# A change to a kernel

A Trainium2 kernel in Tile. Each change is traced through the code before it is run; then its result is given, and at the end why.

## The inputs

From the reference program:

~~~python
D_MODEL = 1024
BATCH = 1
SEQ = 512
DEPTH = 2
GRID_W = 64
CTX_LEN = 256
N_MIXERS = 2
N_HEADS = 16
HEAD_DIM = D_MODEL // N_HEADS
D_FF = 2816
CONV_WIDTH = 31
WIN_R = 8
WIN_C = 16
N_MOD = 9
N_CONV_LAYERS = (DEPTH + 1) // 2
N_NA_LAYERS = DEPTH // 2
RMS_EPS = 1e-6
LN_EPS = 1e-5
MASK_VALUE = -1e30
kernel_name = 'hybrid_conformer_natten_dit_trunk'
_drawn_inputs = setup_inputs
def setup_inputs(seed: int = 0) -> dict:
    key = jax.random.key(seed)
    ks = iter(jax.random.split(key, 32))
    def nrm(shape, scale):
        return jax.random.normal(next(ks), shape, jnp.float32) * scale
    D, F = D_MODEL, D_FF
    return {
        'x': nrm((BATCH, SEQ, D), 1.0),
        'c': nrm((BATCH, D), 1.0),
        'ctx': nrm((BATCH, CTX_LEN, D), 1.0),
        'c_ctx': nrm((D,), 1.0),
        'mod_w': nrm((DEPTH, D, N_MOD * D), 0.5 * D ** -0.5),
        'mod_b': nrm((DEPTH, N_MOD * D), 0.02),
        'norm_g': 1.0 + nrm((DEPTH, 3, D), 0.05),
        'ffn_w_gate': nrm((DEPTH, 2, D, F), D ** -0.5),
        'ffn_w_up': nrm((DEPTH, 2, D, F), D ** -0.5),
        'ffn_w_down': nrm((DEPTH, 2, F, D), F ** -0.5),
        'conv_w_pw1': nrm((N_CONV_LAYERS, D, 2 * D), D ** -0.5),
        'conv_b_pw1': nrm((N_CONV_LAYERS, 2 * D), 0.02),
        'conv_w_dw': nrm((N_CONV_LAYERS, CONV_WIDTH, D), CONV_WIDTH ** -0.5),
        'conv_b_dw': nrm((N_CONV_LAYERS, D), 0.02),
        'conv_ln_g': 1.0 + nrm((N_CONV_LAYERS, D), 0.05),
        'conv_ln_b': nrm((N_CONV_LAYERS, D), 0.02),
        'conv_w_pw2': nrm((N_CONV_LAYERS, D, D), D ** -0.5),
        'conv_b_pw2': nrm((N_CONV_LAYERS, D), 0.02),
        'na_w_qkv': nrm((N_NA_LAYERS, D, 3 * D), D ** -0.5),
        'na_b_qkv': nrm((N_NA_LAYERS, 3 * D), 0.02),
        'na_rpb': nrm((N_NA_LAYERS, N_HEADS, 2 * WIN_R - 1, 2 * WIN_C - 1), 0.1),
        'na_w_o': nrm((N_NA_LAYERS, D, D), D ** -0.5),
        'na_b_o': nrm((N_NA_LAYERS, D), 0.02),
        'final_g': 1.0 + nrm((D,), 0.05),
    }
def setup_inputs(seed=0):
    import zlib
    import numpy as np
    out = dict(_drawn_inputs(seed))
    spreads = {}
    factors = {'norm_g': 3.039,
     'conv_b_pw1': 8.0,
     'conv_b_dw': 7.992,
     'conv_ln_g': 5.219,
     'conv_ln_b': 8.0,
     'conv_b_pw2': 8.0,
     'na_b_qkv': 8.0,
     'na_rpb': 8.0,
     'na_b_o': 8.0}
    for name, (base, spread) in spreads.items():
        noise = np.random.default_rng([zlib.crc32(name.encode()), seed]).standard_normal(out[name].shape)
        drawn = base * np.exp(spread * noise) if base else spread * noise
        out[name] = jnp.asarray(drawn.astype(out[name].dtype))
    for name, factor in factors.items():
        out[name] = (out[name] * factor).astype(out[name].dtype)
    return out
~~~

## The kernel

This version passes the check below. Parts that the changes do not touch are left out, as marked.

~~~python
from contextlib import ExitStack
import numpy as np
import concourse.bass as bass
import concourse.tile as tile
from concourse import mybir
from concourse.masks import make_identity
# ... lines 7 to 12 stand in the diff
P = 128
D = 1024
NC = 8
FF = 2816
NF = FF // P
TL, TC = 512, 256
# ... lines 19 to 30 stand in the diff
PAR = {}
for _name, _n in (("c", 16), ("mod_b", 144), ("norm_g", 48), ("b_pw1", 16), ("w_dw", 8 * TAPS),
                  ("b_dw", 8), ("ln_g", 8), ("ln_b", 8), ("b_pw2", 8), ("b_qk", 16), ("b_o", 8),
                  ("final_g", 8), ("mask", 96)):
    PAR[_name] = (_off, _n)
    _off += _n
NPAR = _off
@with_exitstack
def tile_trunk(ctx: ExitStack, tc, xin, cb, par, modp, modv, gu, dn, pw1, pw2, wqk, wv, wo, bv, rpb, out):
    nc = tc.nc
    const = ctx.enter_context(tc.tile_pool(name="const", bufs=1))
    main = ctx.enter_context(tc.tile_pool(name="main", bufs=8))
    psum = ctx.enter_context(tc.tile_pool(name="psum", bufs=8, space=bass.MemoryType.PSUM))
    def ps():
        return psum.tile([P, 512], F32, tag="ps", name="ps")
    def tmp(w=T):
        return main.tile([P, T], F32, tag="t", name="t", bufs=5)[:, :w]
    parts = const.tile([P, NPAR], F32, name="parts")
    nc.sync.dma_start(parts, par)
    def pv(name, i=0, n=None):
        o, k = PAR[name]
        return parts[:, o + i:o + i + (k if n is None else n)]
    ident = const.tile([P, P], F32, name="ident")
# ... lines 54 to 67 stand in the diff
        hi = main.tile([P, 1024], F32R, tag="whi", name="whi", bufs=3)
        lo = main.tile([P, 1024], F32R, tag="wlo", name="wlo", bufs=3)
        nc.scalar.activation(hi[:, :cols], raw[:, :cols], AF.Copy)
        nc.vector.tensor_tensor(lo[:, :cols], raw[:, :cols], hi[:, :cols].bitcast(F32), ALU.subtract)
        return hi, lo
    def split(hi, lo, src):
        nc.scalar.activation(hi, src, AF.Copy)
        nc.vector.tensor_tensor(lo, src, hi.bitcast(F32), ALU.subtract)
    def mm3(po, w, acts, o, n, first=True, last=True):
        whi, wlo = w
        k = len(acts)
        for i, (ah, al) in enumerate(acts):
            s = slice(i * P, (i + 1) * P)
            nc.tensor.matmul(po, lhsT=whi[:, s], rhs=ah[:, o:o + n], start=first and i == 0, stop=False)
# ... lines 82 to 89 stand in the diff
        mods[l, n] = t
        return t
    def derived(l, n):
        t = const.tile([P, 2, NC], F32, tag=f"dv{l}_{n}", name=f"dv{l}_{n}")
        return t
    derv = {}
    def both(ap):
        return ap.rearrange("p (s c) -> p s c", s=1).broadcast_to([P, 2, NC])
    def finish_mod(l, n, bias=None):
        t = mods[l, n]
        nc.vector.tensor_tensor(t, t, both(pv("mod_b", (l * 9 + n) * 8, 8)), ALU.add)
        if n % 3 == 1:
            d = derv[l, n] = derived(l, n)
            nc.vector.scalar_tensor_tensor(d, t, 1.0, both(pv("norm_g", (l * 3 + n // 3) * 8, 8)), ALU.add, ALU.mult)
        elif n in (2, 8):
            d = derv[l, n] = derived(l, n)
            nc.vector.tensor_scalar(d, t, 0.5, None, ALU.mult)
# ... lines 107 to 149 stand in the diff
                f = f0 + j
                wg = load(gu[idx, f, 0])
# ... lines 152 to 198 stand in the diff
        nc.sync.dma_start(sbc, cb.partition_broadcast(P))
        nc.scalar.activation(sbc, sbc, AF.Silu)
        todo = list(units)
        def step(k):
            for _ in range(k):
# ... lines 204 to 210 stand in the diff
                m = mods[l, n]
                for s in range(2):
                    junk = pool.tile([P, 1024], F32, tag="junk", name="junk", bufs=1)
                    nc.vector.scalar_tensor_tensor(junk, raw, 1.0, sbc[:, s, :], ALU.mult, ALU.mult,
                                                   accum_out=m[:, s, c:c + 1])
                if c == NC - 1:
                    finish_mod(l, n)
# ... lines 218 to 283 stand in the diff
        def taps_dve(c, u):
            for k in range(TAPS):
                w = pv("w_dw", c * TAPS + k, 1)
                for o, n, uo in SP:
                    yo = y[c][:, o:o + n]
                    if k == 0:
                        nc.vector.tensor_scalar(yo, u[:, uo:uo + n], w, pv("b_dw", c, 1), ALU.mult, ALU.add)
                    else:
                        nc.vector.scalar_tensor_tensor(yo, u[:, uo + k:uo + k + n], w, yo, ALU.mult, ALU.add)
        def u_split(u):
            uh = cv.tile([P, UW], F32R, tag="uh", name="uh", bufs=2)
            ul = cv.tile([P, UW], F32R, tag="ul", name="ul", bufs=2)
            split(uh, ul, u)
            return uh, ul
        def taps_pe(c, uhl):
            uh, ul = uhl
            pos = [ps()[:, :n] for o, n, uo in SP]
            for k in range(TAPS):
                i = c * TAPS + k
                dh = cv.tile([P, P], F32R, tag="dh", name="dh", bufs=4)
                dl = cv.tile([P, P], F32R, tag="dl", name="dl", bufs=4)
                nc.scalar.activation(dh, ident, AF.Copy, scale=pv("w_dw", i, 1))
                nc.scalar.activation(dl, ident, AF.Copy, scale=wlo_t[:, i:i + 1])
                for (o, n, uo), po in zip(SP, pos):
                    a = slice(uo + k, uo + k + n)
                    nc.tensor.matmul(po, lhsT=dh, rhs=uh[:, a], start=k == 0, stop=False)
                    nc.tensor.matmul(po, lhsT=dh, rhs=ul[:, a], start=False, stop=False)
                    nc.tensor.matmul(po, lhsT=dl, rhs=uh[:, a], start=False, stop=k == TAPS - 1)
# ... lines 312 to 345 stand in the diff
                nc.scalar.activation(yo, yo, AF.Silu, bias=pv("ln_b", c, 1), scale=pv("ln_g", c, 1))
# ... lines 347 to 352 stand in the diff
                pd = ps()[:, :n]
                mm3(pd, w, z, o, n)
                t = tmp(n)
                nc.scalar.activation(t, pd, AF.Identity, bias=derv[0, 5][:, s, d:d + 1], scale=mods[0, 5][:, s, d:d + 1])
                xo = x[d][:, o:o + n]
                if s == 0:
                    q = tmp(n)
                    nc.vector.tensor_tensor(q.rearrange("p (g r c) -> p r g c", g=8, r=8),
                                            xo.rearrange("p (r g c) -> p r g c", g=8, r=8),
                                            t.rearrange("p (r g c) -> p r g c", g=8, r=8), ALU.add)
# ... lines 363 to 392 stand in the diff
        for i in range(2):
            row = []
            for a in range(2):
                pair = tuple(at.tile([P, TL], F32R, tag=f"q{i}{a}{b}", name=f"q{i}{a}{b}") for b in range(2))
                zr = slice(64, 128) if a == 0 else slice(0, 64)
                for t in pair:
                    nc.vector.tensor_scalar(t[zr], x[0][zr, :TL], 0.0, None, ALU.mult)
                row.append(pair)
            qsets.append(row)
        MV = (0, 1, 1, 2)
# ... lines 403 to 428 stand in the diff
                whi, wlo = load(wv[vh, kp])
                for i in range(6):
                    ts = slice(i * P, (i + 1) * P)
                    for j in range(2):
                        hh, hl = h[2 * kp + j]
                        cs = slice(j * 512, (j + 1) * 512)
                        st, sp = kp == 0 and j == 0, kp == 3 and j == 1
                        nc.tensor.matmul(pvs[i], lhsT=hh[:, ts], rhs=whi[:, cs], start=st, stop=False)
                        nc.tensor.matmul(pvs[i], lhsT=hh[:, ts], rhs=wlo[:, cs], start=False, stop=False)
                        nc.tensor.matmul(pvs[i], lhsT=hl[:, ts], rhs=whi[:, cs], start=False, stop=sp)
            bvt = tmp(512)
            nc.sync.dma_start(bvt, bv[vh].partition_broadcast(P))
            vt = [at.tile([P, 512], F32, tag=f"v{i}", name=f"v{i}") for i in range(6)]
            for i in range(6):
                nc.vector.tensor_tensor(vt[i], pvs[i], bvt, ALU.add)
            vs = [at.tile([P, 512], F32, tag=f"vs{i}", name=f"vs{i}") for i in range(3)]
            for i in range(3):
                nc.gpsimd.dma_start(vs[i][0:64], vt[i][64:128])
                nc.gpsimd.dma_start(vs[i][64:128], vt[i + 1][0:64])
            return [(vt[0], vt[1]), (vs[0], vs[1]), (vs[1], vs[2]), (vt[2], vt[3])], (vt[4], vt[5])
        def pair_bias(hp):
            b = at.tile([P, 2, RPB_SPAN], F32, tag="bias", name="bias", bufs=2)
            for g2 in range(2):
                for r in range(8):
                    p0 = g2 * 64 + r * 8
# ... lines 454 to 516 stand in the diff
            mm3(pd, w, oh, 0, TL)
# ... lines 518 to 533 stand in the diff
    return np.ascontiguousarray(w.reshape(k // P, P, m // P, P).transpose(2, 1, 0, 3)).reshape(m // P, P, k)
def _cols(v):
    return np.asarray(v).reshape(-1, P).T
def _mask():
    m = np.zeros((P, 3, 32), np.float32)
    for v, n in ((0, 0), (1, 1), (2, 3)):
        cs = min(max(n * 16 - 8, 0), 32)
        for p in range(P):
            qc = 16 * n + 8 * (p // 64) + p % 8
            qs = min(max(qc - 8, 0), 48)
            for kk in range(32):
# ... lines 545 to 547 left out
def _layout(i):
    i = {k: np.asarray(v) for k, v in i.items()}
    g = {}
    xs = np.concatenate([i["x"][0].T, i["ctx"][0].T], axis=1)
    g["xin"] = xs.reshape(NC, P, T)
    g["cb"] = np.stack([i["c"][0], i["c_ctx"]])
    mb = i["mod_b"].reshape(-1)
    g["par"] = np.concatenate([
        np.stack([_cols(i["c"][0]), _cols(i["c_ctx"])], axis=-1).reshape(P, 16),
        _cols(mb), _cols(i["norm_g"]), _cols(i["conv_b_pw1"][0]),
        i["conv_w_dw"][0].reshape(TAPS, NC, P).transpose(2, 1, 0).reshape(P, NC * TAPS),
# ... lines 559 to 566 stand in the diff
    w1 = i["conv_w_pw1"][0]
    g["pw1"] = np.stack([_tiles(w1[:, :D]), _tiles(w1[:, D:])], axis=1).reshape(16, P, D)
    g["pw2"] = _tiles(i["conv_w_pw2"][0])
    wq = i["na_w_qkv"][0]
    g["wqk"] = np.stack([_tiles(wq[:, :D]), _tiles(wq[:, D:2 * D])], axis=1).reshape(16, P, D)
    g["wv"] = wq[:, 2 * D:].reshape(4, 2, P, 2, 512).transpose(3, 0, 2, 1, 4).reshape(2, 4, P, 1024)
    g["wo"] = _tiles(i["na_w_o"][0])
    g["bv"] = i["na_b_qkv"][0][2 * D:].reshape(2, 512)
    rp = np.pad(i["na_rpb"][0], ((0, 0), (0, 0), (16, 16))).reshape(HEADS, -1)
    g["rpb"] = np.stack([np.pad(rp, ((0, 0), (k, 0)))[:, :rp.shape[1]] for k in range(8)])
    return {k: np.ascontiguousarray(v) for k, v in g.items()}
_INS = ["xin", "cb", "par", "modp", "modv", "gu", "dn", "pw1", "pw2", "wqk", "wv", "wo", "bv", "rpb"]
def kernel(**inputs):
# ... lines 580 to 585 left out
    for name in _INS:
        arrays[f"in_{name}"] = g[name]
        args.append(nc.dram_tensor(f"in_{name}", g[name].shape, F32, kind="ExternalInput").ap())
    args.append(nc.dram_tensor("out_0", (NC, P, TL), F32, kind="ExternalOutput").ap())
# ... lines 590 to 594 left out
~~~

## The check

Each version is built for the chip and then run in the instruction-level simulator with its race detector on. The run must end, and the outputs must be finite and agree with the reference within bounds. A version can fail by a data race, a semaphore race, a deadlock, NaN or inf, wrong values, a read of memory that it has not written, or a refusal by the build. The simulator fills memory that was never written with NaN and refuses most reads of bytes that still belong to an earlier tile. Tile gives a tile its slot at its first write; tiles of one tag take their slots in the order in which the code first writes them, while other ready work may be reordered; a deadlock over slots is found when the kernel is built. The race detector takes semaphore waits and drains, with what follows from them, as order. Queue order serves between TensorE's matmuls and transposes, except in the row-tile case below; on another engine it does not order a compute instruction's write after an earlier compute instruction's read, whatever the distance. It also counts as data races, when nothing orders them, two engines on one PSUM bank and 32-partition quadrant, reads included; two matmuls from different row tiles of one tiling mode into one bank and quadrant; and two Pool instructions in which different Q7 cores both read or both write the same 16 partitions, the cores being counted from each operand's start partition. A wait on an engine's compute instruction covers its earlier compute instructions. Most reads of SBUF or PSUM bytes last written under another tensor's name are refused, padding included.

## Change 1, to the kernel above

~~~diff
--- before.py
+++ after.py
@@ -7,6 +7,7 @@
 from concourse._compat import with_exitstack
 F32 = mybir.dt.float32
 F32R = mybir.dt.float32r
+I32 = mybir.dt.int32
 AF = mybir.ActivationFunctionType
 ALU = mybir.AluOpType
 AX = mybir.AxisListType
@@ -19,12 +20,14 @@
 T = TL + TC
 LAT = (0, TL, 0)
 CTX = (TL, TC, 1)
+TB = T + 2
 TAPS = 31
 PADW = 15
 UW = PADW + TL + PADW + TC + PADW
 HEADS = 16
 GROUPS = (6, 6, 5, 5)
-DVE_CHUNKS = 5
+PE_CHUNKS = (2, 5, 7)
+MB = 4
 RPB_W = 63
 RPB_SPAN = 7 * RPB_W + 48
 _off = 0
@@ -54,14 +57,9 @@
     make_identity(nc, ident)
     ones = const.tile([P, P], F32, name="ones")
     nc.vector.memset(ones, 1.0)
-    eps_t = const.tile([P, 2], F32, name="eps_t")
-    nc.vector.memset(eps_t[:, 0:1], 1e-6)
-    nc.vector.memset(eps_t[:, 1:2], 1e-5)
-    x = []
-    for c in range(NC):
-        xt = main.tile([P, T], F32, tag="x", name=f"x{c}", bufs=8)
-        nc.sync.dma_start(xt, xin[c])
-        x.append(xt)
+    x = [main.tile([P, T], F32, tag=f"x{c}", name=f"x{c}", bufs=1) for c in range(NC)]
+    acc = main.tile([P, T], F32, tag="acc", name="acc", bufs=1)
+    rb = main.tile([P, T], F32, tag="rb", name="rb", bufs=1)
     def load(src, cols=1024):
         raw = main.tile([P, 1024], F32, tag="raw", name="raw", bufs=3)
         nc.sync.dma_start(raw[:, :cols], src)
@@ -82,8 +80,8 @@
             nc.tensor.matmul(po, lhsT=whi[:, s], rhs=al[:, o:o + n], start=False, stop=False)
             nc.tensor.matmul(po, lhsT=wlo[:, s], rhs=ah[:, o:o + n], start=False, stop=last and i == k - 1)
     def h_tiles(i):
-        return (main.tile([P, T], F32R, tag="hhi", name=f"hhi{i}", bufs=8),
-                main.tile([P, T], F32R, tag="hlo", name=f"hlo{i}", bufs=8))
+        return (main.tile([P, TB], F32R, tag="hhi", name=f"hhi{i}", bufs=8),
+                main.tile([P, TB], F32R, tag="hlo", name=f"hlo{i}", bufs=8))
     mods = {}
     def mod_tile(l, n):
         t = const.tile([P, 2, NC], F32, tag=f"mod{l}_{n}", name=f"mod{l}_{n}")
@@ -107,43 +105,85 @@
         elif n == 5:
             d = derv[l, n] = derived(l, n)
             nc.vector.tensor_tensor(d, t, both(pv("b_pw2" if l == 0 else "b_o")), ALU.mult)
-    def rstd_from(sum_ps, n, eps_i):
-        v = tmp(n)
-        nc.vector.tensor_scalar(v, sum_ps, 1.0 / D, (1e-6, 1e-5)[eps_i], ALU.mult, ALU.add)
-        ln = tmp(n)
-        nc.scalar.activation(ln, sum_ps, AF.Ln, bias=eps_t[:, eps_i:eps_i + 1], scale=1.0 / D)
-        r0 = main.tile([P, TL], F32, tag="nr", name="nr", bufs=2)[:, :n]
-        nc.scalar.activation(r0, ln, AF.Exp, scale=-0.5)
-        a = tmp(n)
-        nc.vector.scalar_tensor_tensor(a, r0, -0.5, r0, ALU.mult, ALU.mult)
-        nc.vector.tensor_tensor(a, a, v, ALU.mult)
-        nc.vector.scalar_tensor_tensor(r0, a, 1.5, r0, ALU.add, ALU.mult)
-        return r0
-    def ones_sum(acc, n):
-        p = ps()
-        nc.tensor.matmul(p[:, :n], lhsT=ones, rhs=acc, start=True, stop=True)
-        return p[:, :n]
-    def rms(st):
-        o, n, _ = st
-        acc = main.tile([P, TL], F32, tag="nr", name="acc", bufs=2)[:, :n]
-        for c in range(NC):
-            if c == 0:
-                nc.scalar.activation(acc, x[c][:, o:o + n], AF.Square)
-            else:
-                sq = tmp(n)
-                nc.scalar.activation(sq, x[c][:, o:o + n], AF.Square)
-                nc.vector.tensor_tensor(acc, acc, sq, ALU.add)
-        return rstd_from(ones_sum(acc, n), n, 0)
-    def norm_mod(h, st, r, A, B):
-        o, n, s = st
-        for c in range(NC):
-            t = tmp(n)
-            nc.vector.scalar_tensor_tensor(t, x[c][:, o:o + n], A[:, s, c:c + 1], r, ALU.mult, ALU.mult)
+    def newton_rsqrt(sums, k, eps):
+        sm = main.tile([P, 4, 8], F32, tag="nwt", name="nwt", bufs=2)
+        v, y, q = sm[:, 0, :k], sm[:, 1, :k], sm[:, 2, :k]
+        nc.vector.tensor_scalar(v, sums, 1.0 / D, eps, ALU.mult, ALU.add)
+        nc.vector.tensor_scalar(y.bitcast(I32), v.bitcast(I32), -0.5, 1597463007.0, ALU.mult, ALU.add)
+        for _ in range(3):
+            nc.vector.tensor_tensor(q, y, y, ALU.mult)
+            nc.vector.scalar_tensor_tensor(q, q, -0.5, v, ALU.mult, ALU.mult)
+            nc.vector.scalar_tensor_tensor(y, q, 1.5, y, ALU.add, ALU.mult)
+        return y
+    def col_sums(p, src, n, first=True, last=True):
+        for i in range(n // P):
+            nc.tensor.matmul(p[:, i:i + 1], lhsT=src[:, i * P:(i + 1) * P], rhs=ones[:, 0:1], start=first, stop=last)
+    def spread(y, n):
+        k = n // P
+        dg = tmp(n)
+        nc.vector.tensor_tensor(dg.rearrange("p (k t) -> p k t", k=k),
+                                ident.rearrange("p (o t) -> p o t", o=1).broadcast_to([P, k, P]),
+                                y.rearrange("p (k o) -> p k o", o=1).broadcast_to([P, k, P]), ALU.mult)
+        p = ps()[:, :n]
+        nc.tensor.matmul(p, lhsT=ones, rhs=dg, start=True, stop=True)
+        return p
+    def square_in(c, o, n):
+        xo, ao = x[c][:, o:o + n], acc[:, o:o + n]
+        if c == 0:
+            nc.scalar.activation(ao, xo, AF.Square)
+        else:
+            sq = tmp(n)
+            nc.scalar.activation(sq, xo, AF.Square)
+            nc.vector.tensor_tensor(ao, ao, sq, ALU.add)
+    def rms_rows(streams):
+        for o, n, s in streams:
+            p = ps()
+            col_sums(p, acc[:, o:o + n], n)
+            y = newton_rsqrt(p[:, :n // P], n // P, 1e-6)
+            nc.scalar.activation(rb[:, o:o + n], spread(y, n), AF.Copy)
+    def scaled_parts(h, c, streams, A, B):
+        for o, n, s in streams:
+            a = A[:, s, c:c + 1]
             hi, lo = h[c][0][:, o:o + n], h[c][1][:, o:o + n]
-            nc.scalar.activation(hi, t, AF.Identity, bias=B[:, s, c:c + 1])
-            nc.vector.scalar_tensor_tensor(lo, t, B[:, s, c:c + 1], hi.bitcast(F32), ALU.add, ALU.subtract)
-    def ffn(idx, h, hid, streams, gate, bg):
+            nc.scalar.activation(hi, x[c][:, o:o + n], AF.Identity, scale=a)
+            nc.vector.scalar_tensor_tensor(lo, x[c][:, o:o + n], a, hi.bitcast(F32), ALU.mult, ALU.subtract)
+        e = streams[-1][0] + streams[-1][1]
+        for j in range(2):
+            b = B[:, j if len(streams) > 1 else 0, c:c + 1]
+            split(h[c][0][:, e + j:e + j + 1], h[c][1][:, e + j:e + j + 1], b)
+    def modulated(h, streams, A, B):
+        for o, n, s in streams:
+            for c in range(NC):
+                t = tmp(n)
+                nc.vector.scalar_tensor_tensor(t, x[c][:, o:o + n], A[:, s, c:c + 1], rb[:, o:o + n], ALU.mult, ALU.mult)
+                hi, lo = h[c][0][:, o:o + n], h[c][1][:, o:o + n]
+                nc.scalar.activation(hi, t, AF.Identity, bias=B[:, s, c:c + 1])
+                nc.vector.scalar_tensor_tensor(lo, t, B[:, s, c:c + 1], hi.bitcast(F32), ALU.add, ALU.subtract)
+    def new_h():
+        return [h_tiles(c) for c in range(NC)]
+    BOTH = (LAT, CTX)
+    def unit(w, h, pieces):
+        res = []
+        for o, n, m, s in pieces:
+            p = ps()
+            mm3(p[:, :m], w, h, o, m)
+            res.append((p, o, n, s))
+        return res, res[-1][0], pieces[-1][1]
+    FULL = ((0, TL, TL, 0), (TL, TC, TC + 2, 1))
+    HALVES = ((0, 256, 256, 0), (256, 256, 258, 0))
+    def shift_cols(p, n, bias=None):
+        b = main.tile([P, 2], F32, tag="bcol", name="bcol", bufs=6)
+        if bias is None:
+            nc.vector.tensor_copy(b, p[:, n:n + 2])
+        else:
+            nc.vector.tensor_scalar(b, p[:, n:n + 2], bias, None, ALU.add)
+        return b
+    def by_rows(res, t):
+        for p, o, n, s in res:
+            nc.vector.tensor_tensor(t[:, o:o + n], p[:, :n], rb[:, o:o + n], ALU.mult)
+    def ffn(idx, h, hid, pieces, gate, bg, done):
         f0 = 0
+        e = pieces[-1][0] + pieces[-1][1]
         for gi, gn in enumerate(GROUPS):
             hids = []
             for j in range(gn):
@@ -152,47 +192,39 @@
                 wu = load(gu[idx, f, 1])
                 hh = hid.tile([P, T], F32R, tag="hidh", name="hidh", bufs=6)
                 hl = hid.tile([P, T], F32R, tag="hidl", name="hidl", bufs=6)
+                rg, pb, n = unit(wg, h, pieces)
+                bg_ = shift_cols(pb, n)
                 sg = tmp()
-                for o, n, s in streams:
-                    pg = ps()[:, :n]
-                    mm3(pg, wg, h, o, n)
-                    pu = ps()[:, :n]
-                    mm3(pu, wu, h, o, n)
-                    nc.scalar.activation(sg[:, o:o + n], pg, AF.Silu)
-                    nc.vector.tensor_tensor(sg[:, o:o + n], sg[:, o:o + n], pu, ALU.mult)
-                e = streams[-1][0] + streams[-1][1]
-                split(hh[:, :e], hl[:, :e], sg[:, :e])
+                by_rows(rg, sg)
+                ru, pb, n = unit(wu, h, pieces)
+                bu = shift_cols(pb, n)
+                tu = tmp()
+                by_rows(ru, tu)
+                for o, n, s in streams_of(pieces):
+                    nc.scalar.activation(sg[:, o:o + n], sg[:, o:o + n], AF.Silu, bias=bg_[:, s:s + 1])
+                    nc.vector.scalar_tensor_tensor(tu[:, o:o + n], tu[:, o:o + n], bu[:, s:s + 1], sg[:, o:o + n],
+                                                   ALU.add, ALU.mult)
+                split(hh[:, :e], hl[:, :e], tu[:, :e])
                 hids.append((hh, hl))
                 bg()
-            last = gi == len(GROUPS) - 1 and len(streams) > 1
-            def down_w(d):
-                return load(dn[idx, d, :, f0 * P:(f0 + gn) * P], gn * P)
-            def down_one(d, w, st):
-                o, n, s = st
-                pd = ps()[:, :n]
-                mm3(pd, w, hids, o, n)
-                nc.vector.scalar_tensor_tensor(x[d][:, o:o + n], pd, gate[:, s, d:d + 1], x[d][:, o:o + n],
-                                               ALU.mult, ALU.add)
-            if not last:
-                for d in range(NC):
-                    w = down_w(d)
-                    for st in streams:
-                        down_one(d, w, st)
-                    if d % 3 == 1:
-                        bg()
-            else:
-                ws = []
-                for d in range(NC):
-                    w = down_w(d)
-                    ws.append(w)
-                    down_one(d, w, LAT)
-                yield
-                for d in range(NC - 1, -1, -1):
-                    w = ws[d] if d >= NC - 3 else down_w(d)
-                    down_one(d, w, CTX)
+            last = gi == len(GROUPS) - 1
+            for d in range(NC):
+                w = load(dn[idx, d, :, f0 * P:(f0 + gn) * P], gn * P)
+                for o, n, s in streams_of(pieces):
+                    p = ps()[:, :n]
+                    mm3(p, w, hids, o, n)
+                    nc.vector.scalar_tensor_tensor(x[d][:, o:o + n], p, gate[:, s, d:d + 1], x[d][:, o:o + n],
+                                                   ALU.mult, ALU.add)
+                    if last:
+                        square_in(d, o, n)
+                if last:
+                    done(d)
+                elif d % 3 == 1:
+                    bg()
             f0 += gn
-        yield
-    def nothing():
+    def streams_of(pieces):
+        return BOTH if pieces is FULL else (LAT,)
+    def nothing(*_):
         pass
     def mod_background(pool, units):
         sbc = pool.tile([P, 2, D], F32, tag="sbc", name="sbc", bufs=1)
@@ -204,7 +236,7 @@
                 if not todo:
                     return
                 u, l, n, c = todo.pop(0)
-                raw = pool.tile([P, 1024], F32, tag="mraw", name="mraw", bufs=3)
+                raw = pool.tile([P, 1024], F32, tag="mraw", name="mraw", bufs=MB)
                 nc.sync.dma_start(raw, modv[u])
                 if c == 0:
                     mod_tile(l, n)
@@ -218,66 +250,65 @@
         return step
     UN = {}
     u = 0
-    for l, n0 in ((0, 2), (1, 0)):
-        for n in range(n0, 9):
-            for c in range(NC):
-                UN[l, n, c] = u
-                u += 1
+    for l in range(2):
+        for n in range(9):
+            if (l, n) != (0, 1):
+                for c in range(NC):
+                    UN[l, n, c] = u
+                    u += 1
     def unit_list(l, ns):
         return [(UN[l, n, c], l, n, c) for n in ns for c in range(NC)]
     with tc.tile_pool(name="ffn0", bufs=1) as hid:
         sT = const.tile([P, NC, 2], F32, name="sT")
         nc.scalar.activation(sT, pv("c").rearrange("p (k s) -> p k s", s=2), AF.Silu)
-        shift = mod_tile(0, 0)
         scale = mod_tile(0, 1)
         A = derv[0, 1] = derived(0, 1)
-        rl = rms(LAT)
-        rc = rms(CTX)
+        step = mod_background(hid, unit_list(0, [0] + list(range(2, 9))))
+        h = new_h()
         for c in range(NC):
             pm = ps()
-            for n in range(2):
-                raw = hid.tile([P, 1024], F32, tag="mraw", name="mraw", bufs=3)
-                nc.sync.dma_start(raw, modp[2 * c + n])
-                for k in range(NC):
-                    nc.tensor.matmul(pm[:, 2 * n:2 * n + 2], lhsT=raw[:, k * P:(k + 1) * P], rhs=sT[:, k, :],
-                                     start=k == 0, stop=k == NC - 1)
-            for n, t in ((0, shift), (1, scale)):
-                nc.vector.tensor_scalar(t[:, :, c], pm[:, 2 * n:2 * n + 2], pv("mod_b", n * 8 + c, 1), None, ALU.add)
+            raw = hid.tile([P, 1024], F32, tag="mraw", name="mraw", bufs=MB)
+            nc.sync.dma_start(raw, modp[c])
+            for k in range(NC):
+                nc.tensor.matmul(pm[:, :2], lhsT=raw[:, k * P:(k + 1) * P], rhs=sT[:, k, :],
+                                 start=k == 0, stop=k == NC - 1)
+            nc.vector.tensor_scalar(scale[:, :, c], pm[:, :2], pv("mod_b", 8 + c, 1), None, ALU.add)
             nc.vector.tensor_scalar(A[:, :, c], scale[:, :, c], 1.0, pv("norm_g", c, 1), ALU.add, ALU.mult)
-        h = [h_tiles(c) for c in range(NC)]
-        norm_mod(h, LAT, rl, A, shift)
-        norm_mod(h, CTX, rc, A, shift)
-        step = mod_background(hid, unit_list(0, range(2, 9)))
-        for _ in range(1):
-            step(8)
-        run = ffn(0, h, hid, (LAT, CTX), derv[0, 2], lambda: step(2))
-        next(run)
-        rl = rms(LAT)
-        h = [h_tiles(c) for c in range(NC)]
-        norm_mod(h, LAT, rl, derv[0, 4], mods[0, 3])
-        next(run)
-        rc = rms(CTX)
-        norm_mod(h, CTX, rc, derv[0, 4], mods[0, 3])
+            nc.sync.dma_start(x[c], xin[c])
+            square_in(c, 0, T)
+            step(1)
+        for c in range(NC):
+            scaled_parts(h, c, BOTH, A, mods[0, 0])
+        rms_rows(BOTH)
+        step(8)
+        hn = new_h()
+        ffn(0, h, hid, FULL, derv[0, 2], lambda: step(2),
+            lambda d: scaled_parts(hn, d, BOTH, derv[0, 4], mods[0, 3]))
+        rms_rows(BOTH)
+        h = hn
         step(99)
     with tc.tile_pool(name="conv", bufs=1) as cv:
-        wlo_t = const.tile([P, NC * TAPS], F32, name="wlo_t")
-        whi_t = const.tile([P, NC * TAPS], F32R, name="whi_t")
+        wlo_t = cv.tile([P, NC * TAPS], F32, name="wlo_t")
+        whi_t = cv.tile([P, NC * TAPS], F32R, name="whi_t")
         split(whi_t, wlo_t, pv("w_dw"))
         y = [cv.tile([P, T], F32, tag=f"y{c}", name=f"y{c}") for c in range(NC)]
         def pw1_chunk(c):
             wa = load(pw1[2 * c])
             wg = load(pw1[2 * c + 1])
-            u = cv.tile([P, UW], F32, tag="u", name="u", bufs=3)
+            u = cv.tile([P, UW], F32, tag="u", name="u", bufs=4)
             for z in (0, PADW + TL, UW - PADW):
                 nc.vector.memset(u[:, z:z + PADW], 0.0)
+            rg, pb, n = unit(wg, h, FULL)
+            bg = shift_cols(pb, n, pv("b_pw1", 8 + c, 1))
             sg = tmp()
+            by_rows(rg, sg)
+            ra, pb, n = unit(wa, h, FULL)
+            ba = shift_cols(pb, n, pv("b_pw1", c, 1))
+            ta = tmp()
+            by_rows(ra, ta)
             for (o, n, s), uo in ((LAT, PADW), (CTX, 2 * PADW + TL)):
-                pa = ps()[:, :n]
-                mm3(pa, wa, h, o, n)
-                pg = ps()[:, :n]
-                mm3(pg, wg, h, o, n)
-                nc.scalar.activation(sg[:, o:o + n], pg, AF.Sigmoid, bias=pv("b_pw1", 8 + c, 1))
-                nc.vector.scalar_tensor_tensor(u[:, uo:uo + n], pa, pv("b_pw1", c, 1), sg[:, o:o + n],
+                nc.scalar.activation(sg[:, o:o + n], sg[:, o:o + n], AF.Sigmoid, bias=bg[:, s:s + 1])
+                nc.vector.scalar_tensor_tensor(u[:, uo:uo + n], ta[:, o:o + n], ba[:, s:s + 1], sg[:, o:o + n],
                                                ALU.add, ALU.mult)
             return u
         SP = ((0, TL, 0), (TL, TC, PADW + TL))
@@ -312,34 +343,41 @@
             for (o, n, uo), po in zip(SP, pos):
                 nc.scalar.activation(y[c][:, o:o + n], po, AF.Identity, bias=pv("b_dw", c, 1))
         us = {}
-        for c in range(NC):
+        order = list(range(NC))
+        behind = []
+        def taps(c):
+            if c in PE_CHUNKS:
+                taps_pe(c, us.pop(c))
+            else:
+                taps_dve(c, us.pop(c))
+        for c in order:
             u = pw1_chunk(c)
-            if c < DVE_CHUNKS:
-                taps_dve(c, u)
-            else:
-                us[c] = u_split(u)
-            if c - 1 in us:
-                taps_pe(c - 1, us.pop(c - 1))
-        for c in sorted(us):
-            taps_pe(c, us[c])
-        z = [h_tiles(c) for c in range(NC)]
+            us[c] = u_split(u) if c in PE_CHUNKS else u
+            behind.append(c)
+            if len(behind) > 1:
+                taps(behind.pop(0))
+        taps(behind.pop(0))
+        z = new_h()
         def ln(st):
             o, n, s = st
-            acc = main.tile([P, TL], F32, tag="nr", name="acc", bufs=2)[:, :n]
-            nc.vector.tensor_tensor(acc, y[0][:, o:o + n], y[1][:, o:o + n], ALU.add)
+            a = acc[:, o:o + n]
+            nc.vector.tensor_tensor(a, y[0][:, o:o + n], y[1][:, o:o + n], ALU.add)
             for c in range(2, NC):
-                nc.vector.tensor_tensor(acc, acc, y[c][:, o:o + n], ALU.add)
-            mps = ones_sum(acc, n)
-            mu = tmp(n)
-            nc.scalar.activation(mu, mps, AF.Copy, scale=1.0 / D)
-            p2 = ps()[:, :n]
+                nc.vector.tensor_tensor(a, a, y[c][:, o:o + n], ALU.add)
+            mps = ps()[:, :n]
+            nc.tensor.matmul(mps, lhsT=ones, rhs=a, start=True, stop=True)
+            p2 = ps()
             for c in range(NC):
                 yo = y[c][:, o:o + n]
-                nc.vector.tensor_tensor(yo, yo, mu, ALU.subtract)
+                nc.vector.scalar_tensor_tensor(yo, mps, -1.0 / D, yo, ALU.mult, ALU.add)
                 sq = tmp(n)
                 nc.scalar.activation(sq, yo, AF.Square)
-                nc.tensor.matmul(p2, lhsT=ones, rhs=sq, start=c == 0, stop=c == NC - 1)
-            r = rstd_from(p2, n, 1)
+                if c == 0:
+                    nc.vector.tensor_copy(a, sq)
+                else:
+                    nc.vector.tensor_tensor(a, a, sq, ALU.add)
+            col_sums(p2, a, n)
+            r = spread(newton_rsqrt(p2[:, :n // P], n // P, 1e-5), n)
             for c in range(NC):
                 yo = y[c][:, o:o + n]
                 nc.vector.tensor_tensor(yo, yo, r, ALU.mult)
@@ -347,6 +385,7 @@
                 split(z[c][0][:, o:o + n], z[c][1][:, o:o + n], yo)
         ln(LAT)
         ln(CTX)
+        h = new_h()
         for d in range(NC):
             w = load(pw2[d])
             for o, n, s in (LAT, CTX):
@@ -363,30 +402,22 @@
                     nc.scalar.activation(xo, q, AF.Copy)
                 else:
                     nc.vector.tensor_tensor(xo, xo, t, ALU.add)
-        h = [h_tiles(c) for c in range(NC)]
-        rl = rms(LAT)
-        norm_mod(h, LAT, rl, derv[0, 7], mods[0, 6])
-        rc = rms(CTX)
-        norm_mod(h, CTX, rc, derv[0, 7], mods[0, 6])
+                square_in(d, o, n)
+        for d in range(NC):
+            scaled_parts(h, d, BOTH, derv[0, 7], mods[0, 6])
+        rms_rows(BOTH)
     with tc.tile_pool(name="ffn1", bufs=1) as hid:
         step = mod_background(hid, unit_list(1, range(9)))
-        run = ffn(1, h, hid, (LAT, CTX), derv[0, 8], lambda: step(3))
-        next(run)
+        hn = new_h()
+        ffn(1, h, hid, FULL, derv[0, 8], lambda: step(3),
+            lambda d: scaled_parts(hn, d, BOTH, derv[1, 1], mods[1, 0]))
+        rms_rows(BOTH)
         step(99)
-        rl = rms(LAT)
-        h = [h_tiles(c) for c in range(NC)]
-        norm_mod(h, LAT, rl, derv[1, 1], mods[1, 0])
-        next(run)
-        rc = rms(CTX)
-        norm_mod(h, CTX, rc, derv[1, 1], mods[1, 0])
-        run = ffn(2, h, hid, (LAT, CTX), derv[1, 2], nothing)
-        next(run)
-        rl = rms(LAT)
-        h = [h_tiles(c) for c in range(NC)]
-        norm_mod(h, LAT, rl, derv[1, 4], mods[1, 3])
-        next(run)
-        rc = rms(CTX)
-        norm_mod(h, CTX, rc, derv[1, 4], mods[1, 3])
+        h = hn
+        ffn(2, h, hid, FULL, derv[1, 2], nothing, nothing)
+        rms_rows(BOTH)
+        h = new_h()
+        modulated(h, BOTH, derv[1, 4], mods[1, 3])
     with tc.tile_pool(name="att", bufs=1) as at:
         o_sb = [at.tile([P, TL], F32, tag=f"o{c}", name=f"o{c}") for c in range(NC)]
         qsets = []
@@ -403,26 +434,27 @@
         KK = (16, 8, 8, 0)
         KS = (0, 64, 192, 256)
         o_m, _ = PAR["mask"]
-        def qk_proj(hp):
-            wq = load(wqk[2 * hp])
-            wk = load(wqk[2 * hp + 1])
+        def q_proj(hp):
+            w = load(wqk[2 * hp])
             p = ps()
-            mm3(p, wq, h, 0, TL)
+            mm3(p, w, h, 0, TL)
             q = tmp(TL)
             nc.vector.tensor_scalar(q, p, pv("b_qk", hp, 1), 0.125, ALU.add, ALU.mult)
-            qs = qsets[hp % 2]
             for a in range(2):
                 r = slice(64 * a, 64 * a + 64)
-                split(qs[a][0][r], qs[a][1][r], q[r])
+                split(qsets[hp % 2][a][0][r], qsets[hp % 2][a][1][r], q[r])
+        ks_ = {}
+        def k_proj(hp):
+            w = load(wqk[2 * hp + 1])
             kt = tmp()
-            for o, n, s in (LAT, CTX):
-                p = ps()[:, :n]
-                mm3(p, wk, h, o, n)
-                nc.scalar.activation(kt[:, o:o + n], p, AF.Identity, bias=pv("b_qk", 8 + hp, 1))
             kh = at.tile([P, T], F32R, tag="kh", name="kh", bufs=2)
             kl = at.tile([P, T], F32R, tag="kl", name="kl", bufs=2)
+            ks_[hp] = kh, kl
+            for o, n, s in BOTH:
+                p = ps()[:, :n]
+                mm3(p, w, h, o, n)
+                nc.scalar.activation(kt[:, o:o + n], p, AF.Identity, bias=pv("b_qk", 8 + hp, 1))
             split(kh, kl, kt)
-            return qs, (kh, kl)
         def v_proj(vh):
             pvs = [ps() for _ in range(6)]
             for kp in range(4):
@@ -454,63 +486,79 @@
                     i0 = (7 - r) * RPB_W + 15 - 8 * g2
                     nc.sync.dma_start(b[p0:p0 + 8], rpb[:, 2 * hp:2 * hp + 2, i0:i0 + RPB_SPAN])
             return b
-        def attend(hp, qs, k, vblk, vctx):
-            kh, kl = k
-            biases = pair_bias(hp)
+        biases, scores, vparts = {}, {}, {}
+        def score(hp, n):
+            kh, kl = ks_[hp]
+            qsl = slice(n * P, (n + 1) * P)
+            S = scores[hp, n] = []
+            for a in range(2):
+                qh, ql = qsets[hp % 2][a]
+                s = ps()
+                for o, ko in ((0, KS[n]), (256, TL)):
+                    ks = slice(ko, ko + 256)
+                    so = s[:, o:o + 256]
+                    nc.tensor.matmul(so, lhsT=qh[:, qsl], rhs=kh[:, ks], start=True, stop=False)
+                    nc.tensor.matmul(so, lhsT=qh[:, qsl], rhs=kl[:, ks], start=False, stop=False)
+                    nc.tensor.matmul(so, lhsT=ql[:, qsl], rhs=kh[:, ks], start=False, stop=True)
+                S.append(s)
+        def attend(hp, n):
+            qsl = slice(n * P, (n + 1) * P)
+            S = scores.pop((hp, n))
+            PT = []
+            for a in range(2):
+                s = S[a]
+                bm = at.tile([P, 4, 8, 8], F32, tag="bm", name="bm", bufs=2)
+                b = biases[hp][:, a, :]
+                bsrc = bass.AP(tensor=b.tensor, offset=b.offset + KK[n], ap=[b.ap[0], [8, 4], [RPB_W, 8], [1, 8]])
+                m = parts[:, o_m + 32 * MV[n]:o_m + 32 * MV[n] + 32]
+                msrc = bass.AP(tensor=m.tensor, offset=m.offset, ap=[m.ap[0], [8, 4], [0, 8], [1, 8]])
+                nc.vector.tensor_tensor(bm, bsrc, msrc, ALU.add)
+                nc.vector.tensor_tensor(s[:, :256], s[:, :256], bm.rearrange("p a b c -> p (a b c)"), ALU.add)
+                st = at.tile([P, 4], F32, tag="st", name="st", bufs=6)
+                nc.vector.tensor_reduce(st[:, 0:1], s, axis=AX.X, op=ALU.max, negate=True)
+                p = tmp(512)
+                nc.scalar.activation(p, s, AF.Exp, bias=st[:, 0:1], accum_out=st[:, 1:2])
+                nc.vector.reciprocal(st[:, 2:3], st[:, 1:2])
+                nc.vector.tensor_scalar(p, p, st[:, 2:3], None, ALU.mult)
+                pt = ps()
+                for i in range(4):
+                    nc.tensor.transpose(pt[:, i * P:(i + 1) * P], p[:, i * P:(i + 1) * P], ident)
+                pts = tmp(512)
+                nc.scalar.activation(pts, pt, AF.Copy)
+                PT.append(pts)
+            vblk, vctx = vparts[hp // 4]
+            po = ps()
+            for a in range(2):
+                c0 = (hp % 4) * P + a * 64
+                for i, v in enumerate(vblk[n] + vctx):
+                    nc.tensor.matmul(po[64 * a:64 * a + 64, :P], lhsT=v[:, c0:c0 + 64], rhs=PT[a][:, i * P:(i + 1) * P],
+                                     start=i == 0, stop=i == 3)
+            nc.vector.tensor_copy(o_sb[hp][:, qsl], po[:, :P])
+        vparts[0] = v_proj(0)
+        biases[0] = pair_bias(0)
+        q_proj(0)
+        k_proj(0)
+        score(0, 0)
+        for hp in range(NC):
             for n in range(4):
-                qsl = slice(n * P, (n + 1) * P)
-                S = []
-                for a in range(2):
-                    qh, ql = qs[a]
-                    s = ps()
-                    for o, ko in ((0, KS[n]), (256, TL)):
-                        ks = slice(ko, ko + 256)
-                        so = s[:, o:o + 256]
-                        nc.tensor.matmul(so, lhsT=qh[:, qsl], rhs=kh[:, ks], start=True, stop=False)
-                        nc.tensor.matmul(so, lhsT=qh[:, qsl], rhs=kl[:, ks], start=False, stop=False)
-                        nc.tensor.matmul(so, lhsT=ql[:, qsl], rhs=kh[:, ks], start=False, stop=True)
-                    S.append(s)
-                PT = []
-                for a in range(2):
-                    s = S[a]
-                    bm = at.tile([P, 4, 8, 8], F32, tag="bm", name="bm", bufs=2)
-                    b = biases[:, a, :]
-                    bsrc = bass.AP(tensor=b.tensor, offset=b.offset + KK[n], ap=[b.ap[0], [8, 4], [RPB_W, 8], [1, 8]])
-                    m = parts[:, o_m + 32 * MV[n]:o_m + 32 * MV[n] + 32]
-                    msrc = bass.AP(tensor=m.tensor, offset=m.offset, ap=[m.ap[0], [8, 4], [0, 8], [1, 8]])
-                    nc.vector.tensor_tensor(bm, bsrc, msrc, ALU.add)
-                    nc.vector.tensor_tensor(s[:, :256], s[:, :256], bm.rearrange("p a b c -> p (a b c)"), ALU.add)
-                    st = at.tile([P, 4], F32, tag="st", name="st", bufs=6)
-                    nc.vector.tensor_reduce(st[:, 0:1], s, axis=AX.X, op=ALU.max, negate=True)
-                    p = tmp(512)
-                    nc.scalar.activation(p, s, AF.Exp, bias=st[:, 0:1], accum_out=st[:, 1:2])
-                    nc.vector.reciprocal(st[:, 2:3], st[:, 1:2])
-                    nc.vector.tensor_scalar(p, p, st[:, 2:3], None, ALU.mult)
-                    pt = ps()
-                    for i in range(4):
-                        nc.tensor.transpose(pt[:, i * P:(i + 1) * P], p[:, i * P:(i + 1) * P], ident)
-                    pts = tmp(512)
-                    nc.scalar.activation(pts, pt, AF.Copy)
-                    PT.append(pts)
-                po = ps()
-                for a in range(2):
-                    c0 = (hp % 4) * P + a * 64
-                    for i, v in enumerate(vblk[n] + vctx):
-                        nc.tensor.matmul(po[64 * a:64 * a + 64, :P], lhsT=v[:, c0:c0 + 64], rhs=PT[a][:, i * P:(i + 1) * P],
-                                         start=i == 0, stop=i == 3)
-                nc.vector.tensor_copy(o_sb[hp][:, qsl], po[:, :P])
-        nxt = None
-        for hp in range(NC):
-            if hp % 4 == 0:
-                vblk, vctx = v_proj(hp // 4)
-            cur = qk_proj(hp) if nxt is None else nxt
-            nxt = None
-            if hp % 4 != 3:
-                nxt = qk_proj(hp + 1)
-            attend(hp, *cur, vblk, vctx)
-        oh = [h_tiles(c) for c in range(NC)]
+                nx = hp + 1
+                if nx < NC:
+                    if n == 0:
+                        biases[nx] = pair_bias(nx)
+                        q_proj(nx)
+                    if n == 1:
+                        k_proj(nx)
+                if n < 3:
+                    score(hp, n + 1)
+                elif nx < NC:
+                    score(nx, 0)
+                if n == 0 and hp == 4:
+                    vparts[1] = v_proj(1)
+                attend(hp, n)
+        oh = new_h()
         for c in range(NC):
             split(oh[c][0][:, :TL], oh[c][1][:, :TL], o_sb[c])
+        h = new_h()
         for d in range(NC):
             w = load(wo[d])
             pd = ps()
@@ -518,16 +566,16 @@
             t = tmp(TL)
             nc.scalar.activation(t, pd, AF.Identity, bias=derv[1, 5][:, 0, d:d + 1], scale=mods[1, 5][:, 0, d:d + 1])
             nc.vector.tensor_tensor(x[d][:, :TL], x[d][:, :TL], t, ALU.add)
-        h = [h_tiles(c) for c in range(NC)]
-        rl = rms(LAT)
-        norm_mod(h, LAT, rl, derv[1, 7], mods[1, 6])
+            square_in(d, 0, TL)
+        for d in range(NC):
+            scaled_parts(h, d, (LAT,), derv[1, 7], mods[1, 6])
+        rms_rows((LAT,))
     with tc.tile_pool(name="ffn3", bufs=1) as hid:
-        for _ in ffn(3, h, hid, (LAT,), derv[1, 8], nothing):
-            pass
-        rl = rms(LAT)
+        ffn(3, h, hid, HALVES, derv[1, 8], nothing, nothing)
+        rms_rows((LAT,))
         for c in range(NC):
             t = tmp(TL)
-            nc.vector.scalar_tensor_tensor(t, x[c][:, :TL], pv("final_g", c, 1), rl, ALU.mult, ALU.mult)
+            nc.vector.scalar_tensor_tensor(t, x[c][:, :TL], pv("final_g", c, 1), rb[:, :TL], ALU.mult, ALU.mult)
             nc.sync.dma_start(out[c], t)
 def _tiles(w):
     k, m = w.shape
@@ -559,8 +607,9 @@
         _cols(i["conv_b_dw"][0]), _cols(i["conv_ln_g"][0]), _cols(i["conv_ln_b"][0]), _cols(i["conv_b_pw2"][0]),
         _cols(i["na_b_qkv"][0][:2 * D]), _cols(i["na_b_o"][0]), _cols(i["final_g"]), _mask()], axis=1)
     mw = i["mod_w"]
-    g["modp"] = np.stack([_tiles(mw[0][:, :D]), _tiles(mw[0][:, D:2 * D])], axis=1).reshape(16, P, D)
-    g["modv"] = np.concatenate([mw[0][:, 2 * D:].T.reshape(-1, P, D), mw[1].T.reshape(-1, P, D)])
+    g["modp"] = _tiles(mw[0][:, D:2 * D])
+    g["modv"] = np.concatenate([mw[0][:, :D].T.reshape(-1, P, D), mw[0][:, 2 * D:].T.reshape(-1, P, D),
+                                mw[1].T.reshape(-1, P, D)])
     gate, up, down = (i[k].reshape(4, *i[k].shape[2:]) for k in ("ffn_w_gate", "ffn_w_up", "ffn_w_down"))
     g["gu"] = np.stack([np.stack([_tiles(gate[k]), _tiles(up[k])], axis=1) for k in range(4)])
     g["dn"] = np.stack([_tiles(down[k]) for k in range(4)])
~~~

### Trace

1. The hunks, in order.
- `I32`; `TB` = 770, `PE_CHUNKS`, `MB` = 4.
- `eps_t` goes; `x` gets one tag per chunk; new tiles `acc`, `rb`.
- Tags `hhi`, `hlo` widen to 770 columns, still 8 slots each.
- `rstd_from`, `rms`, `norm_mod` and tag `nr` give way to `newton_rsqrt`, `col_sums`, `spread`, `square_in`, `rms_rows`, `scaled_parts`, `modulated`, `unit`, `shift_cols`, `by_rows` (tags `nwt`, `bcol`, `ps`, `t`).
- `ffn`: no `yield`, callback `done(d)`, two `t` tiles per chunk.
- `mraw` gets 4 slots.
- `UN` indices, ffn0 prologue, `wlo_t`/`whi_t` in `cv`, `u` with 4 slots.
- Order of the taps; `ln` uses `acc` and reads `mps` from PSUM.
- `h = new_h()` before pw2; ffn1 and ffn2 calls.
- `qk_proj` splits into `q_proj` and `k_proj`.
- `attend` splits into `score` and `attend`; `v_proj(1)` moves between them.
- Tail uses `rb`; host layout of `modp`, `modv`.

2. Modulation units. `UN` skips (0,1): n=0 gets 0..7, n=2 gets 8..15, layer 1 starts at 64. `modv` concatenates the blocks in that order. In ffn0 eight `step(1)` calls finish `mods[0, 0]` before `scaled_parts` reads it, and `step(8)` makes `derv[0, 2]`. `bg()` runs 22 + 3×3 = 31 times before the first `done`. That is room for 62 units against the 48 left in ffn0, and 93 against 72 in ffn1. The names that `done` reads exist in time.

3. Does `hn = new_h()` ask for a ninth `hhi` slot while `h` is live? The slot comes at the first write, in `done(d)`. The last read of `h` is `unit(wu, h, pieces)` at f=21, which needs nothing from `hn`. In conv, the new `h` is written after the whole pw2 loop has read `z`; the same holds for `oh`. Eight slots serve.

4. Shift columns. For `BOTH`, e = 768 and `scaled_parts` writes columns 768 and 769. `FULL` reads `(TL, TC, TC + 2, 1)`, columns 512..769, into 258 PSUM columns, and `shift_cols` takes 256..257. For `(LAT,)`, e = 512, and `HALVES` reads 256..513, all written. `modulated` leaves 768..769 unwritten, and its readers stop at column 767.

5. `col_sums` uses `start=True` on each column. The Trainium skill, page "PSUM — Partial Sum Buffer", states that such a matmul clears written-bits and leaves data alone; no column accumulates, so the sums stand. `by_rows` and the `mps` operation each take one PSUM input. The seed in `newton_rsqrt` passes through fp32, which loses low bits, and three Newton rounds recover them. Whether the builder accepts int32 views with float immediates, the Trainium skill does not say. `acc` is first written by `square_in` at c == 0; `rb` by `rms_rows`, which the code places before each `ffn`.

6. SBUF at the attention phase, bytes per partition, tiles padded to 32.
- main: `x` 24576, `acc` and `rb` 6144, `t` 15360, `raw`/`whi`/`wlo` 36864, `hhi`/`hlo` 16×3104 = 49664, `nwt` 256, `bcol` 192: 133056.
- const: `parts` 632×4 = 2528, `ident` and `ones` 1024, 18 mods 1152, 12 derived 768, `sT` 64: 5536.
- att: `o` 16384, `q` 16384, `kh`/`kl` 12288, `v` and `vs` 18432, `bias` 2×3936 = 7872, `bm` 2048, `st` 192: 73600.

The total is 212192. The Trainium skill, page "SBUF — State Buffer", gives about 208 KiB usable, which leaves a few hundred bytes. The passing version sums to 211200 by the same count. The ffn pools need 65536 and conv about 56700, both below att. It fits, narrowly.

7. Attention, ordinary trips, tag `ps` with 8 slots. Before the loop, `v_proj(0)` takes 6 slots with no score live and frees them at the `vt` adds. At hp=0, n=0: two tiles of `score(0, 0)`, one for `q_proj(1)`, two of `score(0, 1)`, then `pt` twice and `po`: at most 8, with several freed early. At hp=2, n=3: `score(3, 0)` reads `qsets[1]` and `ks_[3]`, written at n=0 and n=1. `q_proj(nx)` overwrites a set whose last reader, `score(hp - 1, 3)`, stands earlier in the code. At hp=7, n=3 no new score is made. These trips run.

8. Trip hp=4, n=0. The order of first writes on `ps` is: S(4,0)[0] and S(4,0)[1] from the trip before, `p` of `q_proj(5)`, S(4,1)[0], S(4,1)[1], `pvs[0..5]` from `vparts[1] = v_proj(1)`, then `pt` of a=0 in `attend(4, 0)`. Four scores and six `pvs` make 10. Can enough of them be freed before `pvs[5]` is written?

9. Releases of the scores. The `q_proj` tile frees at once. S(4,0)[0] is last read by `nc.scalar.activation(p, s, AF.Exp, ...)`, which writes a `t` tile. On tag `t` the order is `q`, `bvt`, `p`(a=0), `pts`(a=0), `p`(a=1), `pts`(a=1), then the tiles of `attend(4, 1)`. `p`(a=0) needs no PSUM slot, so S(4,0)[0] can free. `p`(a=1) must follow `pts`(a=0), which reads `pt`(a=0), whose first write must follow that of `pvs[5]`. So S(4,0)[1] is held until `pvs[5]` has a slot, and so are S(4,1)[0] and S(4,1)[1], whose Exp outputs come later still. Three held scores plus `pvs[0..4]` fill all 8 slots.

10. Can an earlier `pvs[i]` finish and free a slot? Its only reader is `nc.vector.tensor_tensor(vt[i], pvs[i], bvt, ALU.add)`, after the kp=3 matmuls. Those need `load(wv[vh, 3])`, the fourth `whi` tile, with `bufs=3`. The kp=0, 1 and 2 tiles are each read by `for i in range(6)`, including i=5, so none is released before `pvs[5]` is written. The cycle is complete: `pvs[5]` waits for a bank; the banks wait for kp=3 or for `pt`; kp=3 waits for a `whi` slot held for `pvs[5]`; `pt` waits behind `pvs[5]`. The old code called `v_proj` with `nxt = None` at `hp % 4 == 3` and no score of the new pair ahead of it, so six slots were obtainable.

11. Remaining places. In conv one chunk lags, so at most two `u` tiles are pending out of 4 slots, and `uh` for chunks 2, 5, 7 is consumed one trip later. In `ln`, `mps`, `p2` and `r` take 3 banks. In `ffn`, `sg` and `tu` take 2 of 5 `t` slots. The final `rb[:, :TL]` is written by `rms_rows((LAT,))` just above.

12. Weighing. The slot cycle of steps 8 to 10 holds on every schedule, since it rests only on first-write order and slot counts, and such a cycle is found when the kernel is built. A refusal could come before it, for the int32 operands or for space with a few hundred bytes of margin, but the printed lines show neither. No simulator fault can be met ahead of a build failure. The forecast is a deadlock over `ps` slots at `v_proj(1)` in trip hp=4, n=0.

Verdict before the run: it deadlocks (chance of passing: 5 in 100).

### Result

The version deadlocked.

~~~text
DeadlockException: Deadlock detected!
Tile hhi0_20784 (needed by I-20800, InstActivation from kernel.py::72) is waiting for a slot of tag 'hhi' of pool 'main' (bufs=8); all of that tag's slots are held by hhi0_17554, hhi1_17556, hhi2_17558, hhi3_17560, hhi4_17562, hhi5_17564, hhi6_17566, hhi7_17568.
Tile whi_19556 (needed by I-19558, InstActivation from kernel.py::68) is waiting for a slot of tag 'whi' (without tag= or offset=, a tile's tag is its name) of pool 'main' (bufs=3); all of that tag's slots are held by whi_19430, whi_19472, whi_19514.
Tile bm_19850 (needed by I-19851, InstTensorTensor from kernel.py::515) is waiting for a slot of tag 'bm' (without tag= or offset=, a tile's tag is its name) of pool 'att' (bufs=2); all of that tag's slots are held by bm_19794, bm_19810.
Tile bias_19892 (needed by I-19893, InstDMACopy from kernel.py::487) is waiting for a slot of tag 'bias' (without tag= or offset=, a tile's tag is its name) of pool 'att' (bufs=2); all of that tag's slots are held by bias_19013, bias_19354.
Tile ps_19427 (needed by I-19464, InstMatmult from kernel.py::468) is waiting for a slot of tag 'ps' (without tag= or offset=, a tile's tag is its name) of pool 'psum' (bufs=8); all of that tag's slots are held by ps_19305, ps_19408, ps_19415, ps_19422, ps_19423, ps_19424, ps_19425, ps_19426.
Tile raw_20002 (needed by I-20003, InstDMACopy from kernel.py::65) is waiting for a slot of tag 'raw' (without tag= or offset=, a tile's tag is its name) of pool 'main' (bufs=3); all of that tag's slots are held by raw_19554, raw_19661, raw_19909.
If the tiles on a line above must be live at the same time, raise bufs= for their tag or give some of them another tag.
  line 639, in kernel: with _tile.TileContext(nc) as tc:
~~~

## Trying a fix

Steps 8 to 10 found this fault: `ps_19427` is `pvs[5]`, refused because `ps_19305`, `ps_19408`, `ps_19415` are the three held scores and `ps_19422` to `ps_19426` are `pvs[0..4]`; `whi_19556` is the kp=3 weight. `v_proj(1)` must come before `score(4, 1)`, with only two scores live.

~~~diff
--- before.py
+++ after.py
@@ -542,4 +542,6 @@
         for hp in range(NC):
             for n in range(4):
+                if n == 0 and hp == 4:
+                    vparts[1] = v_proj(1)
                 nx = hp + 1
                 if nx < NC:
@@ -553,6 +555,4 @@
                 elif nx < NC:
                     score(nx, 0)
-                if n == 0 and hp == 4:
-                    vparts[1] = v_proj(1)
                 attend(hp, n)
         oh = new_h()
~~~

At the new place only the two tiles of `score(4, 0)` are held, and six `pvs` make exactly 8. `attend(3, 3)` stands earlier, so the old `vt` and `vs` tiles and its `po` can be released, and `q_proj(5)` takes a bank after the `vt` adds. No bank is spare, yet none is missing. The remaining risk is a fault in the output projection or values that the build failure hid; SBUF totals do not change. Chance of passing: 83 in 100.

The patched version passed the check.

The pass confirms that the fault is gone for the check; the patched version was not run on a chip. The patch cures it and keeps the change's pipelining. It gives up having `q_proj(5)` and `score(4, 1)` queued ahead of the `v_proj(1)` matmuls. All eight banks are still taken at `pvs[5]`. Calling `v_proj(1)` after `attend(3, 3)` and withholding `score(4, 0)` until then would leave banks spare, at the cost of that early score.

## Why change 1 failed

The rule that decides the case is stated with the check: tiles of one tag are first written in the order in which the code writes them, so a later tile cannot pass one that waits for a slot. The `ps` tag has `bufs=8`, and the Trainium skill, page "PSUM — Partial Sum Buffer", gives 8 banks.

Before the change, `v_proj` was called between whole `attend` calls, with no score of the next pair pending.

On a chip. The build stops while the instructions are being ordered, so no program exists and nothing reaches a chip.

The trace in hindsight. The forecast was right. Steps 9 and 10 decided it: three held scores plus five `pvs` fill 8 slots, and three `whi` tiles block kp=3.

Step 10 misplaces the old call: "called `v_proj` with `nxt = None` at `hp % 4 == 3`". The call stands under `if hp % 4 == 0`; at `hp % 4 == 3` the early `qk_proj` is skipped. The cycle does not depend on this. The lists of first writes are also incomplete: step 8 leaves out `pt`, `pt` and `po` of `attend(3, 3)`, which stand between `score(4, 0)` and `q_proj(5)` and can free, and step 9 leaves out `kt` of `k_proj(5)`, which precedes the tiles of `attend(4, 1)`. Neither omission opens the cycle.

The patched version keeps the same tiles and int32 views, which settles for the build the doubts of step 5 and step 6. The trace named no second fault, and the run showed none.

To carry over. When a change pipelines work so that PSUM tiles are written ahead of their readers, count the slots at the trip where a block needing several live banks at once is called. Add every earlier tile whose release depends, through first-write order on any tag, on a tile written after that block.
